# A change to a kernel

A Trainium2 kernel in Tile. Each change is traced through the code before it is run; then its result is given, and at the end why.

## The inputs

From the reference program:

~~~python
D_MODEL = 1024
BATCH = 1
SEQ = 512
DEPTH = 1
ATT_HEADS = 8
ATT_KV_HEADS = 2
ATT_HEAD_DIM = 128
ATT_GROUP = ATT_HEADS // ATT_KV_HEADS
ROPE_THETA = 500000.0
ROPE_FRACTION = 4
IDX_HEADS = 4
IDX_DIM = 64
TOPK_MAX = 256
Q_BLOCK = 128
SSM_EXPAND = 2
SSM_D_INNER = SSM_EXPAND * D_MODEL
SSM_HEAD_DIM = 64
SSM_HEADS = SSM_D_INNER // SSM_HEAD_DIM
SSM_GROUPS = 4
SSM_STATE = 128
SSM_CONV = 4
SSM_CHUNK = 128
N_BRANCHES = 2
EPS = 1e-6
ATT_Q_DIM = ATT_HEADS * ATT_HEAD_DIM
ATT_KV_DIM = ATT_KV_HEADS * ATT_HEAD_DIM
ATT_ROT_DIM = ATT_HEAD_DIM // ROPE_FRACTION
IDX_ROT_DIM = IDX_DIM // ROPE_FRACTION
SSM_CONV_DIM = SSM_D_INNER + 2 * SSM_GROUPS * SSM_STATE
IN_SPLITS = (ATT_Q_DIM, ATT_KV_DIM, ATT_KV_DIM, ATT_Q_DIM, IDX_HEADS * IDX_DIM, IDX_DIM, IDX_HEADS,
             SSM_D_INNER, SSM_CONV_DIM, SSM_HEADS, N_BRANCHES * D_MODEL)
IN_DIM = sum(IN_SPLITS)
CHUNK = 64
ATTN_HEAD_DIM = 64
ATTN_WIDTH = D_MODEL // 2
ATTN_HEADS = ATTN_WIDTH // ATTN_HEAD_DIM
def setup_inputs(seed=0):
    out = dict(first_inputs(seed))
    for name, value in second_inputs(seed + 1).items():
        if name != "x":
            out[name + "_2"] = value
    return out
def setup_inputs(seed=0):
    import zlib
    import numpy as np
    out = dict(_drawn_inputs(seed))
    spreads = {}
    factors = {'ada_b': 5.642,
     'q_norm_g': 8.0,
     'k_norm_g': 8.0,
     'idx_k_ln_g': 8.0,
     'idx_k_ln_b': 8.0,
     'conv_b': 8.0,
     'd_skip': 4.357,
     'ssm_norm_g': 2.681,
     'norm1_gain_2': 7.149,
     'attn_q_gain_2': 8.0,
     'attn_k_gain_2': 8.0,
     'attn_out_gain_2': 64.0,
     'dn_a_log_2': 3.39,
     'dn_out_gain_2': 22.613,
     'norm2_gain_2': 38.056,
     'peer_query_gain_2': 36.248,
     'attn_rel_bias_2': 4.335}
    for name, (base, spread) in spreads.items():
        noise = np.random.default_rng([zlib.crc32(name.encode()), seed]).standard_normal(out[name].shape)
        drawn = base * np.exp(spread * noise) if base else spread * noise
        out[name] = jnp.asarray(drawn.astype(out[name].dtype))
    for name, factor in factors.items():
        out[name] = (out[name] * factor).astype(out[name].dtype)
    return out
~~~

## The kernel

This version passes the check below. Parts that the changes do not touch are left out, as marked.

~~~python
from contextlib import ExitStack
import numpy as np
import concourse.bass as bass
import concourse.tile as tile
from concourse import mybir
F32 = mybir.dt.float32
F32R = mybir.dt.float32r
F16 = mybir.dt.float16
I32 = mybir.dt.int32
I16 = mybir.dt.int16
U32 = mybir.dt.uint32
AF = mybir.ActivationFunctionType
OP = mybir.AluOpType
AX = mybir.AxisListType
PSUM = bass.MemoryType.PSUM
DRAM = bass.MemoryType.DRAM
P = 128
T = 512
NT = 4
EPS = 1e-6
class Kernel:
# ... lines 22 to 27 left out
    def t(self, pool, shape, dt=F32, tag=None, bufs=None):
        self.n += 1
        kw = {}
        if bufs is not None:
            kw["bufs"] = bufs
        return pool.tile(shape, dt, tag=tag, name=f"{tag}_{self.n}", **kw)
# ... lines 34 to 37 left out
    def split(self, src, hi, lo, scale=None, eng=None):
        nc = self.nc
        eng = eng or nc.vector
# ... lines 41 to 46 left out
    def wload(self, src, eng=None):
        n = 1
        for s in src.shape[1:]:
            n *= s
        raw = self.t(self.wp, [P, 1024], F32, "wr", 4)[:, :n]
        hi = self.t(self.wp, [P, 1024], F32R, "wh", 3)[:, :n]
        lo = self.t(self.wp, [P, 1024], F32R, "wl", 3)[:, :n]
        self.nc.sync.dma_start(raw, src.rearrange("p a b -> p (a b)"))
        self.split(raw, hi, lo, eng=eng)
        b = src.shape[2]
        return hi.rearrange("p (a b) -> p a b", b=b), lo.rearrange("p (a b) -> p a b", b=b)
    def mm3(self, ps, ah, al, bh, bl, first, last):
        mm = self.nc.tensor.matmul
        mm(ps, ah, bh, start=first, stop=False)
        mm(ps, ah, bl, start=False, stop=False)
        self.mm = mm(ps, al, bh, start=False, stop=last)
    def gemm_t(self, src, kb, rhs, ps=None, eng=None):
        if ps is None:
            ps = self.t(self.pg, [P, T], F32, "g")
        for k0 in range(0, kb, 8):
            wh, wl = self.wload(src[:, k0:k0 + 8, :], eng)
            for k in range(8):
# ... lines 69 to 75 stand in the diff
            for t in range(NT):
                for k in range(2):
                    hh, hl = rhs[k0 + k]
                    tt = slice(t * P, t * P + P)
                    f, l = k0 + k == 0, k0 + k == 7
                    mm = self.nc.tensor.matmul
# ... lines 82 to 87 stand in the diff
        if narrow:
            r = []
            for x in parts:
                p = self.t(self.pa, [P, T], F32, "a")[:, :NT]
                for t in range(NT):
                    nc.tensor.matmul(p[:, t:t + 1], x[:, t * P:t * P + P], self.ones[:, 0:1], start=True, stop=True)
                r.append(p)
            return r
        p = self.t(self.pa, [P, T], F32, "a")
# ... lines 97 to 104 left out
    def rstd_bcast(self, pool, ss, scale, tag, narrow=False, mid=None):
        nc = self.nc
        ss = self.colsum(pool, tag, ss, narrow)
        sh = [P, NT, P]
# ... lines 109 to 118 left out
        ss = ss if isinstance(ss, list) else [ss]
        n = ss[0].shape[1]
        v = self.t(pool, [P, n], F32, tag + "_v")
        nc.vector.tensor_scalar(v, ss[0], scale, EPS, op0=OP.mult, op1=OP.add)
# ... lines 123 to 125 left out
        nc.gpsimd.tensor_tensor(r, v, self.mhalf.to_broadcast([P, n]), op=OP.pow)
# ... lines 127 to 131 left out
        self.ones = c("ones", [P, P])
        nc.vector.memset(self.ones, 1.0)
        self.ident = c("ident", [P, P])
        nc.gpsimd.affine_select(self.ident, self.ones, [[-1, P]], OP.is_equal, 0.0, base=0, channel_multiplier=1)
        self.tri = c("tri", [P, P])
        nc.gpsimd.affine_select(self.tri, self.ones, [[1, P]], OP.is_ge, 0.0, base=0, channel_multiplier=-1)
# ... lines 138 to 141 left out
        self.count = c("count", [P, P], F16)
        nc.gpsimd.iota(self.count, [[1, P]], base=0, channel_multiplier=0, allow_small_or_imprecise_dtypes=True)
        self.mhalf = c("mhalf", [P, 1])
# ... lines 145 to 150 left out
        nc.scalar.activation(s, c, AF.Tanh, scale=0.5)
# ... lines 152 to 159 left out
    def sq_add(self, pool, tag, x, k, n, bufs=2, acc=None, one=False):
        nc = self.nc
        if k == 0:
            self.sqa = self.t(pool, [P, T], F32, *(acc or (tag + "a", 1)))
            nc.scalar.activation(self.sqa, x, AF.Square)
            return
        sq = self.t(pool, [P, T], F32, tag, bufs)
        nc.scalar.activation(sq, x, AF.Square)
        if k < n - 1 or one:
            nc.gpsimd.tensor_add(self.sqa, self.sqa, sq)
        if k == n - 1:
            self.ss = [self.sqa] if one else [self.sqa, sq]
# ... lines 172 to 193 stand in the diff
            cp = st.enter_context(tc.tile_pool(name="cp", bufs=1))
            self.cp = cp
            self.wp = st.enter_context(tc.tile_pool(name="wp", bufs=3))
            self.pgst = ExitStack()
            self.pg = self.pgst.enter_context(tc.tile_pool(name="pg", bufs=4, space=PSUM))
            self.pa = self.pgst.enter_context(tc.tile_pool(name="pa", bufs=4, space=PSUM))
# ... lines 200 to 204 left out
    def layer1(self, st0):
        tc, nc, I = self.tc, self.nc, self.i
        cp = self.cp
        with ExitStack() as st:
            hp = st.enter_context(tc.tile_pool(name="hp", bufs=1, side="right"))
            mod = cp.tile([P, 24], F32, tag="mod1", name="mod1")
            G1 = cp.tile([P, 8], F32, tag="G1", name="G1")
            hs = [(self.t(hp, [P, T], F32R, f"hh{k}"), self.t(hp, [P, T], F32R, f"hl{k}")) for k in range(8)]
            with ExitStack() as s0:
                p0 = s0.enter_context(tc.tile_pool(name="p0", bufs=1))
                sc = self.silu_c(p0, "c_b")
                acc = p0.tile([P, 16], F32, tag="acc", name="acc1")
                xs = []
                for k in range(8):
                    x = self.t(p0, [P, T], F32, f"x{k}")
                    nc.sync.dma_start(x, I["xT"][:, k, :])
                    xs.append(x)
                ab = self.load(p0, "ada_b", [P, 24])
                ng = self.load(p0, "norm_g", [P, 8])
                self.ws = []
                def pre(k):
                    if k in (1, 2, 4, 6):
                        k0 = 2 * len(self.ws)
# ... lines 228 to 235 stand in the diff
                for k in range(8):
                    sq = self.t(p0, [P, T], F32, "nm_sq", 4)
                    nc.scalar.activation(sq, xs[k], AF.Square)
                    if k not in (0, 6):
                        nc.vector.tensor_add(sq, sq, sp)
                    if k in (5, 7):
                        ss.append(sq)
                    sp = sq
# ... lines 244 to 248 left out
            with ExitStack() as s1:
                self.ap = s1.enter_context(tc.tile_pool(name="at", bufs=1, reuse_waits="tile"))
                self.sp = s1.enter_context(tc.tile_pool(name="sp", bufs=1, reuse_waits="tile"))
                with tc.tile_pool(name="ap0", bufs=1, side="right", reuse_waits="tile") as self.ap0:
# ... lines 253 to 258 left out
                xs = self.ssd_x(0, hs)
                for g in range(4):
                    y = self.ssd_scan(g, xs)
                    zz = self.ssd_z(g, hs)
                    if g < 3:
                        xs = self.ssd_x(g + 1, hs)
                    self.ssd_gate(g, y, zz)
            self.est = ExitStack()
            self.ep = self.est.enter_context(tc.tile_pool(name="ep", bufs=1, reuse_waits="tile"))
# ... lines 268 to 287 left out
        src = ang
# ... lines 289 to 312 left out
    def att1_pre(self, hs):
        tc, nc, I = self.tc, self.nc, self.i
        ap, a0 = self.ap, self.ap0
        self.rope_tables(a0)
        G = nc.gpsimd
# ... lines 318 to 324 left out
        ps = self.gemm_n(I["w_idx"], 356, hs, G, self.ws)
# ... lines 326 to 353 left out
        ps = self.gemm_n(I["w_kv"], 512, hs)
# ... lines 355 to 370 left out
        sq = self.t(a0, [P, NT, 64], F32, "ln_sq")
        nc.vector.tensor_reduce(s, km, axis=AX.X, op=OP.add)
        nc.vector.tensor_scalar(s, s, -1.0 / 64, None, op0=OP.mult)
        sh = [P, NT, 64]
# ... lines 375 to 377 left out
        nc.vector.tensor_reduce(s2, sq, axis=AX.X, op=OP.add)
# ... lines 379 to 396 left out
        for hp in range(2):
# ... lines 398 to 404 left out
        for i in (1, 2, 3):
            N = P * (i + 1)
# ... lines 407 to 440 left out
        self.late = late
        self.pump(8)
    def pump(self, n):
        for _ in range(n):
            if self.bg:
                self.bg.pop(0)()
    def att1_head(self, h, hs):
# ... lines 448 to 450 left out
        nc.scalar.activation(tz, z, AF.Tanh, scale=0.5)
# ... lines 452 to 455 left out
        for i in range(NT):
            N = P * (i + 1)
# ... lines 458 to 463 left out
    def soft(self, s, N, bias, scale, o, vsb, nb=2):
# ... lines 465 to 471 left out
        nc.scalar.activation(pr, pr, AF.Exp, bias=nm, accum_out=sm)
# ... lines 473 to 502 left out
        nc.scalar.activation(e, e, AF.Exp, scale=-1.0)
# ... lines 504 to 513 left out
    def ssd_pre(self, hs):
        tc, nc, I = self.tc, self.nc, self.i
# ... lines 516 to 526 left out
        sh = [P, NT, 32]
# ... lines 528 to 536 left out
        for nm, lhs in (("ecum", self.tri), ("cdec", self.ones), ("dst", self.gt)):
            ps = self.t(self.pa, [P, T], F32, "a")[:, :P]
# ... lines 539 to 541 left out
            f[nm] = y
        self.ecum, self.cdec = f["ecum"], f["cdec"]
        self.dt2 = self.t(sp, sh, F32, "dt2")
# ... lines 545 to 551 stand in the diff
            self.pump(2)
            if b == 3:
                self.late()
# ... lines 555 to 563 left out
        sh = [P, 4, P]
# ... lines 565 to 573 left out
    def ssd_x(self, g, hs):
        xs = []
# ... lines 576 to 592 left out
    def ssd_scan(self, g, xs):
# ... lines 594 to 610 left out
        hh = slice(8 * g, 8 * g + 8)
        sh = [P, 8, 64]
        state = None
        def decays(c):
            ms = []
# ... lines 616 to 624 left out
        for c in range(NT):
            cc = slice(c * P, c * P + P)
            px = self.t(self.pa, [P, T], F32, "a")
# ... lines 628 to 630 left out
            xc = self.t(sp, sh, F32, "xc", 2)
            nc.vector.tensor_mul(xc, px3, self.dt[:, c, hh].unsqueeze(2).to_broadcast(sh))
            if c < NT - 1:
                xd = self.t(sp, sh, F32, "xd", 1)
                nc.vector.tensor_mul(xd, px3, self.dt2[:, c, hh].unsqueeze(2).to_broadcast(sh))
            ms, nx = nx, decays(c + 1) if c < NT - 1 else None
            if c > 0:
                po = self.t(self.pa, [P, T], F32, "a")
                nc.tensor.matmul(po, C[:, cc], state.rearrange("p h d -> p (h d)"), start=True, stop=True)
# ... lines 640 to 654 stand in the diff
                nc.tensor.matmul(pst, bn[:, c], xd.rearrange("p h d -> p (h d)"), start=True, stop=True)
                p3 = pst.rearrange("p (h d) -> p h d", h=8)
                ns = self.t(sp, sh, F32, "st", 2)
                if state is None:
                    nc.scalar.activation(ns, p3, AF.Copy)
                else:
                    nc.gpsimd.tensor_mul(ns, state, self.cdec[:, c, hh].unsqueeze(2).to_broadcast(sh))
# ... lines 662 to 674 left out
    def gate(self, m, hs, out):
        gp = self.gemm_t(self.i["w_g"][m], 8, hs)
        self.nc.scalar.activation(out, gp, AF.Tanh, scale=0.5)
    def out1(self, st, hs):
# ... lines 679 to 684 stand in the diff
            x = ehalf[m // 4][:, m % 4]
            self.gate(m, hs, x)
            half.append(x)
            self.pump(1 if m else 0)
        def parts(dram, n, tag):
            res = []
            for b in range(n):
                raw = self.t(op, [P, T], F32, "o_raw", 2)
                nc.sync.dma_start(raw, dram[b])
                hi = self.t(op, [P, T], F32R, f"{tag}h{b}")
                lo = self.t(op, [P, T], F32R, f"{tag}l{b}")
# ... lines 696 to 704 left out
        ms = []
        for m in range(8):
# ... lines 707 to 712 left out
            hi = self.t(op, [P, T], F32R, f"ph{m}")
            lo = self.t(op, [P, T], F32R, f"pl{m}")
# ... lines 715 to 718 left out
        ex = [self.t(self.ep, [P, 4, T], F32, f"e{j}") for j in range(2)]
        for m in range(8):
            x = self.t(op, [P, T], F32, "o_raw", 2)
            nc.sync.dma_start(x, I["xT"][:, m, :])
            ps = self.gemm_t(I["w_o"][m], 8, ms)
            y = ex[m // 4][:, m % 4]
            nc.vector.scalar_tensor_tensor(y, ps, self.gate1[:, m:m + 1], x, op0=OP.mult, op1=OP.add)
# ... lines 726 to 731 stand in the diff
        acc = cp.tile([P, 48], F32, tag="acc2", name="acc2")
        ab1 = self.load(pool, "ada_b", [P, 24])
        ab2 = self.load(pool, "ada_b2", [P, 48])
        cur = {}
        def blk(cname, wname, b, out, ab):
# ... lines 737 to 752 left out
    def layer2(self, st0):
        tc, nc, I = self.tc, self.nc, self.i
        cp, mod2 = self.cp, self.mod2
        with ExitStack() as st:
            lp = self.lp = st.enter_context(tc.tile_pool(name="lp", bufs=1, reuse_waits="tile"))
            G = self.load(lp, "norm1_g2", [P, 8])
            nc.vector.scalar_tensor_tensor(G, mod2[:, 8:16], 1.0, G, op0=OP.add, op1=OP.mult)
            with tc.tile_pool(name="hp2", bufs=1, side="right", reuse_waits="tile") as hp:
                hs = [(self.t(hp, [P, T], F32R, f"hh{k}"), self.t(hp, [P, T], F32R, f"hl{k}")) for k in range(8)]
                with tc.tile_pool(name="np2", bufs=1, reuse_waits="tile") as np2:
                    self.norm_mod(np2, self.x1, hs, G, mod2[:, 0:8], self.ss)
                sd = ExitStack()
                self.dk = sd.enter_context(tc.tile_pool(name="dk", bufs=1, reuse_waits="tile"))
                with tc.tile_pool(name="dp", bufs=1, reuse_waits="tile") as self.dp:
# ... lines 767 to 780 stand in the diff
                    zb = self.zb(hs)
                    for _ in scan:
                        next(band)
                        next(band)
                    for _ in band:
                        pass
                    next(zb)
# ... lines 788 to 795 left out
    def dn_pre(self, hs):
        nc, I, lp, dp = self.nc, self.i, self.lp, self.dp
# ... lines 798 to 801 left out
        ps = self.gemm_n(I["w_va0"], 264, hs)
# ... lines 803 to 805 left out
        sh = [P, NT, 4]
# ... lines 807 to 816 left out
        self.softplus(dp, x, sh, "sg_", g)
        nc.vector.scalar_tensor_tensor(g, g, -1.0, a[:, None, :].to_broadcast(sh), op0=OP.mult, op1=OP.mult)
        self.g_h, self.g_l = self.parts(dp, g, sh, "dng")
        f = {}
        for nm, lhs in (("egc", self.tri), ("egl", self.ones), ("kdf", self.gt)):
            p = self.t(self.pa, [P, T], F32, "a")[:, :16]
            nc.tensor.matmul(p, lhs, g.rearrange("p c h -> p (c h)"), start=True, stop=True)
            y = self.t(self.dk, sh, F32, "dn_" + nm)
# ... lines 825 to 841 stand in the diff
            sq = self.t(dp, [P, T], F32, "cv_t", 2)
            nc.scalar.activation(sq, o, AF.Square)
            pb = self.rstd_bcast(dp, [sq], 1.0, "qn")
            nc.vector.scalar_tensor_tensor(o, o, P ** -0.5 if b < 4 else 1.0, pb, op0=OP.mult, op1=OP.mult)
        for b in range(12):
            ps = self.gemm_t(I["w_qkv"][b], 8, hs)
# ... lines 848 to 853 left out
    def dn_tiles(self, tiles):
        self.dn = getattr(self, "dn", None) or [{} for _ in range(NT)]
        steps = [self.dn_tile(t) for t in tiles]
        while steps:
            steps = [s for s in steps if next(s, self) is not self]
            yield
    def dn_tile(self, t):
        nc, dp = self.nc, self.dp
        sh = [P, 4, P]
        V, G = nc.vector, nc.gpsimd
# ... lines 864 to 866 left out
        cc = slice(t * P, t * P + P)
# ... lines 868 to 883 left out
        U = self.t(dp, sh, F32, "U", 2)
# ... lines 885 to 894 left out
        yield
        pv = pt()
        for h in range(4):
            nc.tensor.transpose(pv[:, h], vT[h][:, cc], self.ident)
        vn = self.t(dp, sh, F32, "vn", 2)
# ... lines 900 to 907 stand in the diff
                nc.tensor.transpose(p[:, h], src[:, h], self.ident)
            nc.scalar.activation(dst, p, AF.Copy)
        yield
        flip(X, Y)
        for l in range(1, 7):
            Ub = self.t(dp, sh, F32, "Ub", 2)
            G.tensor_mul(Ub, U, self.lm[l][:, None, :].to_broadcast(sh))
            yield
# ... lines 916 to 951 left out
    def dn_scan(self):
        nc, bp, lp = self.nc, self.bp, self.lp
        sh = [P, 4, P]
        V, G = nc.vector, nc.gpsimd
# ... lines 956 to 960 left out
        for t in range(NT):
# ... lines 962 to 999 left out
            sq = self.t(bp, sh, F32, "sc_t", 1)
# ... lines 1001 to 1008 left out
    def dn_out(self):
        nc, bp, V, ons = self.nc, self.bp, self.nc.vector, self.ons
# ... lines 1011 to 1013 left out
        for h in range(4):
            p = self.t(self.pa, [P, T], F32, "a")
            for t in range(NT):
                nc.tensor.transpose(p[:, t * P:t * P + P], ons[t][:, h], self.ident)
            o = self.zzb[h]
# ... lines 1019 to 1028 stand in the diff
        nc.vector.tensor_scalar(gq[:, 0:1], gq[:, 0:1], 0.125, None, op0=OP.mult)
        sh = [P, 8, 64]
        self.aT = [self.t(self.ep, [P, 4, T], F32, f"e{j}") for j in range(2)]
        def trans(j, xs):
            for t in range(NT):
                p = self.t(self.pa, [P, T], F32, "a")
                for b in range(4):
                    nc.tensor.transpose(p[:, b * P:b * P + P],
                                        xs[t][:, 2 * b:2 * b + 2].rearrange("p h d -> p (h d)"), self.ident)
                nc.scalar.activation(self.aT[j][:, :, t * P:t * P + P], p.rearrange("p (b x) -> p b x", b=4), AF.Copy,
# ... lines 1039 to 1047 stand in the diff
            for t in range(NT):
                x = self.t(dp, sh, F32, "cv_u" if t % 2 else "cv_t", 2)
                nc.scalar.activation(x, ps[t].rearrange("p (h d) -> p h d", h=8), AF.Copy)
                sq = self.t(dp, sh, F32, "qn_d", 1)
                nc.vector.tensor_mul(sq, x, x)
                s = self.t(dp, [P, 8], F32, "bn_s", 2)
                nc.vector.tensor_reduce(s, sq, axis=AX.X, op=OP.add)
# ... lines 1055 to 1061 stand in the diff
        nc, I, lp, bp = self.nc, self.i, self.lp, self.bp
        qT, kT = self.aT
        self.oa = []
        for b in range(4):
            o = self.t(self.pa, [P, T], F32, "a")
            for j in range(2):
                h = 2 * b + j
                rows = slice(64 * j, 64 * j + 64)
                bias = self.t(bp, [P, T], F32, "bias", 2)
                nc.sync.dma_start(bias, I["rel_bias"][h])
                nc.gpsimd.memset(bias[0:64, 448:512], -1e30)
                for i in range(NT):
                    N = P * (i + 1)
# ... lines 1075 to 1087 left out
    def pair(self, pool, x, th, tl, bufs=1):
        hi, lo = self.t(pool, [P, T], F32R, th, bufs), self.t(pool, [P, T], F32R, tl, bufs)
        self.split(x, hi, lo)
        return hi, lo
    def out2(self, parts):
        nc, I = self.nc, self.i
        with self.tc.tile_pool(name="o2", bufs=1, side="right", reuse_waits="tile") as op:
# ... lines 1095 to 1097 left out
            for m in range(8):
# ... lines 1099 to 1103 left out
                self.x2.append(y)
                self.sq_add(op, "x2s", y, m, 8)
                self.pump(4)
    def peer(self, st):
        tc, nc, I = self.tc, self.nc, self.i
        cp = self.cp
# ... lines 1110 to 1117 stand in the diff
        pp = self.pp = st.enter_context(tc.tile_pool(name="pp", bufs=1, side="right", reuse_waits="tile"))
        hs = self.h2 = [(self.t(pp, [P, T], F32R, f"hh{k}"), self.t(pp, [P, T], F32R, f"hl{k}")) for k in range(8)]
        h2n = self.h2n = self.t(pp, [P, 1024], F32, "h2n")
        x2n_d = self.dr.tile([NT, P, 1024], F32, tag="x2n_d", name="x2n_d")
        g2r = self.g2r = self.t(pp, [P, 1024], F32, "g2r")
        with tc.tile_pool(name="np3", bufs=1, reuse_waits="tile") as np3:
            G = self.load(np3, "norm2_g2", [P, 8])
            nc.vector.scalar_tensor_tensor(G, mod2[:, 32:40], 1.0, G, op0=OP.add, op1=OP.mult)
            self.x2n_d = x2n_d
            def mid():
                for t in range(2):
                    self.x2_rows(np3, t)
# ... lines 1130 to 1136 left out
        with tc.tile_pool(name="pr", bufs=6, space=PSUM, reuse_waits="tile") as pr:
            self.pr = pr
            with tc.tile_pool(name="rt", bufs=1, side="right", reuse_waits="tile") as rt:
# ... lines 1140 to 1142 left out
            with tc.tile_pool(name="gb", bufs=1, side="right", reuse_waits="tile") as gb:
                self.g_build(gb)
                self.fill(L0, None)
        with tc.tile_pool(name="pu", bufs=6, space=PSUM, reuse_waits="tile") as pu, \
                tc.tile_pool(name="up", bufs=1, side="right", reuse_waits="tile") as up:
# ... lines 1148 to 1195 left out
    def routing(self, rt):
        nc, I, pp, pr = self.nc, self.i, self.pp, self.pr
        V, G = nc.vector, nc.gpsimd
        hs = self.h2
        qg = self.load(rt, "peer_q_g", [P, 2])
        keys = []
        for j in range(2):
            k = self.load(rt, f"peer_k{j}", [P, P])
            V.tensor_scalar(k, k, qg[:, j:j + 1], None, op0=OP.mult)
            keys.append(k)
# ... lines 1206 to 1221 stand in the diff
                hi, lo = hs[k + j]
                x = self.t(rt, [P, P], F32, "h2x", 2)
# ... lines 1224 to 1229 stand in the diff
        vvs = [self.t(rt, [P, 8, 2, 16], F32, f"vv{t}") for t in range(NT)]
        iis = [self.t(rt, [P, 8, 2, 16], U32, f"ii{t}") for t in range(NT)]
        qT, ready = [], []
        def best(t, hp):
            tt = slice(t * P, t * P + P)
            ps = self.t(pr, [P, T], F32, "a", 5).rearrange("p (a n) -> p a n", a=4)
            s = self.t(rt, [P, 4, P], F32, "sc", 2)
            for j in range(2):
                h = 2 * hp + j
                for k in range(2):
                    nc.tensor.matmul(ps[:, 2 * j + k], qT[2 * h + k][:, tt], keys[k], start=True, stop=True)
                nc.scalar.activation(s[:, 2 * j:2 * j + 2], ps[:, 2 * j:2 * j + 2], AF.Copy, scale=rq[:, t, h:h + 1])
            for j in range(4):
                h, k = 2 * hp + j // 2, j % 2
                v, i = vvs[t][:, h, k], iis[t][:, h, k]
                V.max(v[:, 0:8], s[:, j])
                V.max_index(i[:, 0:8], v[:, 0:8], s[:, j])
# ... lines 1247 to 1252 stand in the diff
            nc.scalar.activation(q, ps, AF.Copy)
            sq = self.t(rt, [P, T], F32, "psq", 2)
            nc.scalar.activation(sq, ps, AF.Square)
            qT.append(q)
            if ready:
                best(*ready.pop(0))
            if b == 0:
                self.rows(rt)
            if b in (1, 2):
# ... lines 1262 to 1279 stand in the diff
            cand = self.t(rt, [P, 8, 50], F32, "cand", 1)
            off = 0
            for a in range(9):
                n = 16 // (a + 1) if a < 8 else 8
                o = slice(off, off + n)
# ... lines 1285 to 1289 left out
            ts = self.t(rt, [P, 8, 16], F32, "ts", 1)
            pi_ = self.t(rt, [P, 8, 16], U32, "pi", 1)
            for h in range(8):
                c = cand[:, h]
                V.max(ts[:, h, 0:8], c)
                V.max_index(pi_[:, h, 0:8], ts[:, h, 0:8], c)
# ... lines 1296 to 1327 stand in the diff
            for m in (8, 4, 2):
                V.tensor_tensor(eq[:, :, :m], eq[:, :, :m], eq[:, :, m:2 * m], op=OP.add)
            f1 = self.t(rt, [P, 2, P], F32, "f1", 1)
            e5 = eq.rearrange("p (h k) c s -> p h k c s", k=2)
            for k in range(2):
                self.pace = V.tensor_tensor(f1[:, k].rearrange(hk, h=8), e5[:, :, k, 0], e5[:, :, k, 1], op=OP.add)
            if t != 3:
                self.gstep(2)
            self.route_end(rt, t, e, f1)
        for t in order:
# ... lines 1338 to 1344 stand in the diff
        V = nc.vector
        sh = [P, 8, 16]
        sm = self.t(rt, [P, 8], F32, "gs", 1)
        V.tensor_reduce(sm, e, axis=AX.X, op=OP.add)
        V.reciprocal(sm, sm)
        if t == 3:
            V.scalar_tensor_tensor(f1[:, 0], f1[:, 0], 128.0, f1[:, 1], op0=OP.mult, op1=OP.add)
            self.idx = self.t(pp, [P, P], U32, "idx")
# ... lines 1353 to 1362 stand in the diff
        nc.tensor.transpose(p[:, 2 * P:3 * P], e.rearrange("p h k -> p (h k)"), self.ident)
        i12 = self.t(pp, [P, 2, P], F16, f"i12_{t}")
        nc.scalar.activation(i12, p[:, :2 * P].rearrange("p (a b) -> p a b", a=2), AF.Copy)
        g = self.t(rt, [P, P], F32, "gf", 1)
        nc.scalar.activation(g, p[:, 2 * P:3 * P], AF.Copy, scale=32768.0)
        gh = self.t(pp, [P, P], F16, f"gT{t}")
        V.tensor_copy(gh, g)
        gl = self.t(pp, [P, P], F16, f"gl{t}")
# ... lines 1371 to 1393 left out
    def g_build(self, gb):
# ... lines 1395 to 1397 left out
        sh = [P, NB // 2, P, 2]
        io = self.t(gb, [P, P, 2], F16, "io", 1)
        V = nc.vector
# ... lines 1401 to 1403 left out
        for c in range(self.ND // CH):
            stage = self.t(gb, [P, P, CH], F32, "stage", 2)
            t = c * CH // P
            for j0 in range(0, CH, NB):
# ... lines 1408 to 1418 left out
                for q in range(NB // 4):
# ... lines 1420 to 1425 left out
                    nc.scalar.activation(stage[:, :, tok:tok + 4], p.rearrange("p j n -> p n j"), AF.Copy,
                                         scale=1.0 / 32768)
            for q in range(0, P, 64):
                nc.scalar.dma_start(self.g_d[c, :, q:q + 64], stage[:, q:q + 64])
    def fill(self, x, eng):
        self.fillw += x
        while self.fillw >= 1.0:
            self.fillw -= 1.0
            b = self.nd
# ... lines 1435 to 1450 stand in the diff
        nc.scalar.activation(a, ps, AF.Gelu)
        return a
    def up_block(self, b, a):
        nc, up, ND = self.nc, self.up, self.ND
        if a is None:
            a = self.t(up, [P, ND], F32, "ar", 3)
            nc.sync.dma_start(a, self.act_d[b])
        nc_ = ND // self.CH
# ... lines 1459 to 1464 left out
        hi = self.t(up, [P, ND], F32R, "gh", 3)
        lo = self.t(up, [P, ND], F32R, "gl", 3)
# ... lines 1467 to 1469 left out
    def up_mm(self, parts, acc, t, first, last):
        hi, lo, uh, ul = parts
# ... lines 1472 to 1474 left out
    def gather_steps(self):
        nc, tc, pp, I = self.nc, self.tc, self.pp, self.i
        act = self.t(pp, [P, P], F32, "gact", 1)
        w = self.t(pp, [P, P], F32, "gw", 1)
        acc = self.gacc = self.t(pp, [P, 1024], F32, "gacc", 1)
# ... lines 1480 to 1508 left out
def host_layout(inp):
# ... lines 1510 to 1514 left out
    def wt(w):
        K, N = w.shape
# ... lines 1517 to 1529 left out
    q, k, v, za, qi, ki, wi, zs, xbc, dt, gl = s
# ... lines 1531 to 1586 left out
~~~

## The check

Each version is built for the chip and then run in the instruction-level simulator with its race detector on. The run must end, and the outputs must be finite and agree with the reference within bounds. A version can fail by a data race, a semaphore race, a deadlock, NaN or inf, wrong values, a read of memory that it has not written, or a refusal by the build. The simulator fills memory that was never written with NaN and refuses most reads of bytes that still belong to an earlier tile. Tile gives a tile its slot at its first write; tiles of one tag take their slots in the order in which the code first writes them, while other ready work may be reordered; a deadlock over slots is found when the kernel is built.

## Change 1, to the kernel above

~~~diff
--- before.py
+++ after.py
@@ -69,7 +69,7 @@
                 rh, rl = rhs[k0 + k]
                 self.mm3(ps, wh[:, k], wl[:, k], rh, rl, k0 + k == 0, k0 + k == kb - 1)
         return ps
-    def gemm_n(self, src, n, rhs, eng=None, ws=()):
+    def gemm_n(self, src, n, rhs, eng=None, ws=(), mid=None):
         pss = [self.t(self.pg, [P, T], F32, "g")[:, :n] for _ in range(NT)]
         for k0 in range(0, 8, 2):
             wh, wl = ws[k0 // 2] if k0 // 2 < len(ws) else self.wload(src[:, k0:k0 + 2, :], eng)
@@ -82,6 +82,8 @@
                     mm(pss[t], hh[:, tt], wh[:, k], start=f, stop=False)
                     mm(pss[t], hh[:, tt], wl[:, k], start=False, stop=False)
                     mm(pss[t], hl[:, tt], wh[:, k], start=False, stop=l)
+                if mid and t % 2:
+                    mid()
         return pss
     def colsum(self, pool, tag, parts, narrow):
         nc = self.nc
@@ -172,22 +174,14 @@
     def norm_mod(self, pool, xs, hs, G, shift, ss, pre=None, mid=None):
         nc = self.nc
         r = self.rstd_bcast(pool, ss, 1.0 / 1024, "nm", pre is None, mid)
-        if pre is not None:
-            rp, r = r, self.t(pool, [P, T], F32, "nm_r")
-            nc.scalar.activation(r, rp, AF.Copy)
         for k in range(8):
             y = self.t(pool, [P, T], F32, "nm_y", 3)
             hi, lo = hs[k]
             if pre is not None:
-                nc.gpsimd.tensor_mul(y, xs[k], r)
                 pre(k)
-                nc.scalar.activation(y, y, AF.Identity, bias=shift[:, k:k + 1], scale=G[:, k:k + 1])
-                nc.scalar.activation(hi, y, AF.Copy)
-                (nc.gpsimd if k >= 6 else nc.vector).tensor_sub(lo, y, hi.bitcast(F32))
-            else:
-                nc.vector.scalar_tensor_tensor(y, xs[k], G[:, k:k + 1], r, op0=OP.mult, op1=OP.mult)
-                nc.scalar.activation(hi, y, AF.Identity, bias=shift[:, k:k + 1])
-                nc.vector.scalar_tensor_tensor(lo, y, shift[:, k:k + 1], hi.bitcast(F32), op0=OP.add, op1=OP.subtract)
+            nc.vector.scalar_tensor_tensor(y, xs[k], G[:, k:k + 1], r, op0=OP.mult, op1=OP.mult)
+            nc.scalar.activation(hi, y, AF.Identity, bias=shift[:, k:k + 1])
+            nc.vector.scalar_tensor_tensor(lo, y, shift[:, k:k + 1], hi.bitcast(F32), op0=OP.add, op1=OP.subtract)
     def run(self):
         tc, nc = self.tc, self.nc
         with ExitStack() as st:
@@ -228,8 +222,8 @@
                         self.ws.append(self.wload(I["w_idx"][:, k0:k0 + 2, :]))
                     self.mod_block(p0, sc, "ada_w", 8 + k, acc)
                     self.mod_block(p0, sc, "ada_w", k, acc)
-                    nc.vector.tensor_add(mod[:, k:k + 1], acc[:, k:k + 1], ab[:, k:k + 1])
-                    nc.vector.tensor_add(mod[:, 8 + k:9 + k], acc[:, 8 + k:9 + k], ab[:, 8 + k:9 + k])
+                    two = [v[:, :16].rearrange("p (a b) -> p a b", a=2)[:, :, k] for v in (mod, acc, ab)]
+                    nc.vector.tensor_add(*two)
                     nc.vector.scalar_tensor_tensor(G1[:, k:k + 1], mod[:, 8 + k:9 + k], 1.0, ng[:, k:k + 1],
                                                    op0=OP.add, op1=OP.mult)
                 ss = []
@@ -545,7 +539,7 @@
         nc.vector.tensor_mul(self.dt2, f["dst"], dt)
         self.bc = []
         for b in range(8):
-            ps = self.gemm_t(I["w_x"][16 + b], 8, hs, eng=nc.gpsimd if b >= 2 else None)
+            ps = self.gemm_t(I["w_x"][16 + b], 8, hs, eng=nc.gpsimd)
             o = self.t(sp, [P, T], F32, f"bc{b}")
             self.conv(sp, ps, cw[:, 16 + b], cb[:, 16 + b:17 + b], o)
             self.bc.append(o)
@@ -640,15 +634,17 @@
                 yo = self.t(sp, sh, F32, "yo", 1)
                 nc.vector.tensor_mul(yo, po.rearrange("p (h d) -> p h d", h=8),
                                      self.ecum[:, c, hh].unsqueeze(2).to_broadcast(sh))
+                pyo = self.t(self.pa, [P, T], F32, "a")
                 yof = yo.rearrange("p h d -> p (h d)")
+                for b in range(4):
+                    nc.tensor.transpose(pyo[:, b * P:b * P + P], yof[:, b * P:b * P + P], self.ident)
+                nc.vector.tensor_add(y[:, :, cc], y[:, :, cc], pyo.rearrange("p (b l) -> p b l", b=4))
             py = self.t(self.pa, [P, T], F32, "a")
             for b in range(4):
                 yb = py[:, b * P:b * P + P]
                 for j in range(2):
                     h = 2 * b + j
-                    nc.tensor.matmul(yb[64 * j:64 * j + 64], xc[:, h], ms[h // 4][:, h % 4], start=True, stop=c == 0)
-                if c > 0:
-                    nc.tensor.matmul(yb, yof[:, b * P:b * P + P], self.ident, start=False, stop=True)
+                    nc.tensor.matmul(yb[64 * j:64 * j + 64], xc[:, h], ms[h // 4][:, h % 4], start=True, stop=True)
             nc.vector.tensor_add(y[:, :, cc], y[:, :, cc], py.rearrange("p (b l) -> p b l", b=4))
             if c < NT - 1:
                 pst = self.t(self.pa, [P, T], F32, "a")
@@ -679,6 +675,7 @@
         tc, nc, I = self.tc, self.nc, self.i
         op = st.enter_context(tc.tile_pool(name="op", bufs=1, reuse_waits="tile"))
         self.mod_rest(op)
+        self.level_masks()
         half = []
         ehalf = [self.t(self.ep, [P, 4, T], F32, f"e{j}") for j in range(2)]
         for m in range(8):
@@ -726,6 +723,19 @@
             nc.sync.dma_start(self.x1_d[m], y)
             self.x1.append(y)
             self.sq_add(op, "o_mg", y, m, 8)
+    def level_masks(self):
+        nc = self.nc
+        self.lm = []
+        for l in range(7):
+            b = 1 << l
+            m = self.t(self.ep, [P, P], F16, f"lm{l}")
+            nc.gpsimd.memset(m, 0.0)
+            mv = m.rearrange("p (n two x) -> p n two x", two=2, x=b)[:, :, 1, :]
+            n = P // (2 * b)
+            on = self.ones[:, :64].rearrange("p (n x) -> p n x", n=n)
+            nc.gpsimd.affine_select(mv, on, [[-2 * b, n], [0, b]], OP.is_ge, 0.0, base=0, channel_multiplier=1)
+            nc.gpsimd.affine_select(mv, mv, [[2 * b, n], [0, b]], OP.is_ge, 0.0, base=b - 1, channel_multiplier=-1)
+            self.lm.append(m)
     def mod_rest(self, pool):
         nc, cp = self.nc, self.cp
         mod2 = self.mod2 = cp.tile([P, 48], F32, tag="mod2", name="mod2")
@@ -767,14 +777,16 @@
                     self.dn_pre(hs)
                     for _ in self.dn_tiles([0, 1]):
                         pass
-                    pre, tiles = self.band_pre(hs), self.dn_tiles([2, 3])
-                    for n in (3, 6):
-                        next(pre)
-                        for _ in range(n):
-                            next(tiles)
-                    for g in (pre, tiles):
-                        for _ in g:
-                            pass
+                    tiles = self.dn_tiles([2, 3])
+                    self.owed = 0.0
+                    def mid(n):
+                        self.owed += n
+                        while self.owed >= 1.0:
+                            self.owed -= 1.0
+                            next(tiles, None)
+                    self.band_pre(hs, mid)
+                    for _ in tiles:
+                        pass
                 with tc.tile_pool(name="bp", bufs=1, side="right", reuse_waits="tile") as bp:
                     self.bp = self.ap = bp
                     scan, band = self.dn_scan(), self.band()
@@ -825,17 +837,6 @@
             nc.scalar.activation(y, p.rearrange("p (c h) -> p c h", c=NT), AF.Exp)
             f[nm] = y
         self.egc, self.egl, self.kdf = f["egc"], f["egl"], f["kdf"]
-        self.lm = []
-        for l in range(7):
-            b = 1 << l
-            m = self.t(dp, [P, P], F16, f"lm{l}")
-            nc.vector.memset(m, 0.0)
-            mv = m.rearrange("p (n two x) -> p n two x", two=2, x=b)[:, :, 1, :]
-            n = P // (2 * b)
-            on = self.ones[:, :64].rearrange("p (n x) -> p n x", n=n)
-            nc.gpsimd.affine_select(mv, on, [[-2 * b, n], [0, b]], OP.is_ge, 0.0, base=0, channel_multiplier=1)
-            nc.gpsimd.affine_select(mv, mv, [[2 * b, n], [0, b]], OP.is_ge, 0.0, base=b - 1, channel_multiplier=-1)
-            self.lm.append(m)
         self.qkv = []
         def unit(b):
             o = self.qkv[b]
@@ -900,8 +901,9 @@
         nc.scalar.activation(vn, pv, AF.Copy)
         Y = self.t(dp, sh, F32, "Y", 2)
         X = self.t(dp, sh, F32, "X", 2)
-        G.tensor_mul(Y, U, self.lm[0][:, None, :].to_broadcast(sh))
-        G.tensor_sub(Y, self.ident[:, None, :].to_broadcast(sh), Y)
+        E0 = V if t < 2 else G
+        E0.tensor_mul(Y, U, self.lm[0][:, None, :].to_broadcast(sh))
+        E0.tensor_sub(Y, self.ident[:, None, :].to_broadcast(sh), Y)
         def flip(dst, src):
             p = pt()
             for h in range(4):
@@ -1019,10 +1021,10 @@
             V.scalar_tensor_tensor(o, p, gn, o, op0=OP.mult, op1=OP.mult)
             self.ob.append(o)
             yield
-    def band_pre(self, hs):
+    def band_pre(self, hs, mid):
         nc, I, lp, dp = self.nc, self.i, self.lp, self.dp
         G = nc.gpsimd
-        ps = self.gemm_n(I["w_va1"], 256, hs)
+        ps = self.gemm_n(I["w_va1"], 256, hs, mid=lambda: mid(0.5))
         for t in range(NT):
             nc.scalar.activation(self.va[:, t, 256:], ps[t], AF.Copy)
         gq = self.load(dp, "attn_qk_g", [P, 2])
@@ -1039,9 +1041,7 @@
                                      scale=gq[:, j:j + 1])
         xs = None
         for j, w in enumerate(("w_qa", "w_ka")):
-            if j:
-                yield
-            ps = self.gemm_n(I[w], 512, hs)
+            ps = self.gemm_n(I[w], 512, hs, mid=lambda: mid(0.9))
             if j:
                 trans(0, xs)
             xs = []
@@ -1055,7 +1055,6 @@
                 r = self.rstd_small(dp, s, 1.0 / 64, "bn")
                 nc.vector.tensor_mul(x, x, r.unsqueeze(2).to_broadcast(sh))
                 xs.append(x)
-        yield
         with self.tc.issue_after(self.mm.ins):
             trans(1, xs)
     def band(self):
@@ -1110,8 +1109,9 @@
         mod2 = self.mod2
         ND = self.ND = 384
         self.CH = 32
-        L0 = self.L0 = 80
+        L0 = self.L0 = 88
         self.nd = 0
+        self.ahead, self.wd = 0, []
         self.held, self.room = {}, []
         self.fillw = self.gw = 0.0
         self.act_d = self.dr.tile([L0, P, ND], F32, tag="act_d", name="act_d")
@@ -1206,16 +1206,14 @@
         iota16 = self.t(rt, [P, 16, 16], F16, "iota16")
         G.iota(iota16, [[1, 16], [0, 16]], base=0, channel_multiplier=0, allow_small_or_imprecise_dtypes=True)
         first = self.t(rt, [P, 8, P], F16, "first")
-        count = self.t(rt, [P, 8, P], F16, "count")
+        minus = self.t(rt, [P, 9, P], F16, "minus")
         off = 0
         for j in range(8):
             n = 16 // (j + 1)
             off += n
             G.memset(first[:, j], float(off))
-            G.memset(count[:, j], float(n))
-        sel = self.t(rt, [P, 8, 8], F32, "sel")
-        G.affine_select(sel, self.ones[:, :64].rearrange("p (a b) -> p a b", a=8), [[1, 8], [-1, 8]],
-                        OP.is_equal, 0.0, base=0, channel_multiplier=0)
+            G.memset(minus[:, j], -float(n))
+        G.memset(minus[:, 8], -1.0)
         def h2_rows(k):
             p = self.t(pr, [P, T], F32, "a", 5)
             for j in range(4):
@@ -1224,6 +1222,7 @@
                 nc.vector.tensor_add(x, hi.bitcast(F32)[:, self.ND:], lo.bitcast(F32)[:, self.ND:])
                 nc.tensor.transpose(p[:, j * P:j * P + P], x, self.ident)
             nc.scalar.activation(self.h2n[:, k * P:k * P + T], p, AF.Copy)
+        self.i1T, self.i2T, self.gT, self.gl = [], [], [], []
         order = (3, 0, 1, 2)
         ss = self.t(pr, [P, T], F32, "ss", 1)[:, :32].rearrange("p (t h) -> p t h", t=NT)
         rq = self.t(rt, [P, NT, 8], F32, "rq")
@@ -1247,6 +1246,15 @@
                 V.match_replace(s[:, j], v[:, 0:8], s[:, j], -3.0e38)
                 V.max(v[:, 8:16], s[:, j])
                 self.pace = V.max_index(i[:, 8:16], v[:, 8:16], s[:, j])
+        def sums(h, sq):
+            for t in range(NT):
+                nc.tensor.matmul(ss[:, t, h:h + 1], sq[:, t * P:t * P + P], self.ones[:, 0:1], start=True, stop=True)
+            if h % 2:
+                hh = slice(h - 1, h + 1)
+                v = self.t(rt, [P, NT, 2], F32, "rq_v", 2)
+                V.tensor_scalar(v, ss[:, :, hh], 1.0 / 256, EPS, op0=OP.mult, op1=OP.add)
+                G.tensor_tensor(rq[:, :, hh], v, self.mhalf.unsqueeze(2).to_broadcast([P, NT, 2]), op=OP.pow)
+                ready.extend((t, h // 2) for t in order)
         for b in range(16):
             ps = self.gemm_t(I["w_pq"][b], 8, hs, self.t(self.pd, [P, T], F32, "g"), G)
             q = self.t(rt, [P, T], F32, f"qT{b}")
@@ -1262,18 +1270,11 @@
                 h2_rows(4 * b - 4)
             if b % 2:
                 V.tensor_add(sq, sq, sp)
-                for t in range(NT):
-                    nc.tensor.matmul(ss[:, t, b // 2:b // 2 + 1], sq[:, t * P:t * P + P], self.ones[:, 0:1],
-                                     start=True, stop=True)
+                late = sq
+            elif b:
+                sums(b // 2 - 1, late)
             sp = sq
-            if b % 4 == 3:
-                hp = b // 4
-                v = self.t(rt, [P, NT, 2], F32, "rq_v", 2)
-                V.tensor_scalar(v, ss[:, :, 2 * hp:2 * hp + 2], 1.0 / 256, EPS, op0=OP.mult, op1=OP.add)
-                G.tensor_tensor(rq[:, :, 2 * hp:2 * hp + 2], v, self.mhalf.unsqueeze(2).to_broadcast([P, NT, 2]),
-                                op=OP.pow)
-                ready += [(t, hp) for t in order]
-        self.i1T, self.i2T, self.gT, self.gl = [], [], [], []
+        sums(7, late)
         def choose(t, vv, ii):
             iif = self.t(rt, [P, 256, 2], F16, "iif", 1)
             V.tensor_copy(iif, ii.rearrange("p h k n -> p (h k n)").unsqueeze(2).to_broadcast([P, 256, 2]))
@@ -1296,32 +1297,31 @@
                 V.match_replace(c, ts[:, h, 0:8], c, -3.0e38)
                 V.max(ts[:, h, 8:16], c)
                 V.max_index(pi_[:, h, 8:16], ts[:, h, 8:16], c)
-            pf = self.t(rt, [P, P], F16, "pf", 1)
+            tm = self.t(rt, [P, 2, 10, P], F16, "tm", 1)
+            pf = tm[:, 1, 9]
             V.tensor_copy(pf, pi_.rearrange("p h k -> p (h k)"))
+            V.memset(tm[:, 0, 9], 0.0)
             e = self.t(rt, [P, 8, 16], F32, "ge", 2)
             V.tensor_sub(e, ts, ts[:, :, 0:1].to_broadcast([P, 8, 16]))
             self.fill(2, G)
             sh = [P, 8, P]
-            ge = self.t(rt, [P, 2, 8, P], F16, "ge2", 1)
-            V.tensor_tensor(ge[:, 0], pf[:, None, :].to_broadcast(sh), first, op=OP.is_ge)
-            V.tensor_tensor(ge[:, 1], ge[:, 0], count, op=OP.mult)
-            for m in (4, 2, 1):
-                V.tensor_tensor(ge[:, :, :m], ge[:, :, :m], ge[:, :, m:2 * m], op=OP.add)
+            V.tensor_tensor(tm[:, 0, :8], pf[:, None, :].to_broadcast(sh), first, op=OP.is_ge)
+            V.tensor_scalar(tm[:, 0, 8], pf, -42.0, 0.0, op0=OP.add, op1=OP.max)
+            V.tensor_tensor(tm[:, 1, :9], tm[:, 0, :9], minus, op=OP.mult)
+            V.tensor_tensor(tm[:, :, 0:5], tm[:, :, 0:5], tm[:, :, 5:10], op=OP.add)
+            V.tensor_tensor(tm[:, :, 0:2], tm[:, :, 0:2], tm[:, :, 3:5], op=OP.add)
+            V.tensor_tensor(tm[:, :, 0], tm[:, :, 0], tm[:, :, 2], op=OP.add)
             ab = self.t(rt, [P, 8, 2, 16], F16, "ab", 1)
-            x = self.t(rt, [P, P], F16, "px", 1)
-            V.tensor_scalar(x, pf, -42.0, 0.0, op0=OP.add, op1=OP.max)
-            V.tensor_tensor(ge[:, 0, 0], ge[:, 0, 0], x, op=OP.add)
-            V.tensor_tensor(ge[:, 1, 0], ge[:, 1, 0], x, op=OP.add)
+            two = [tm[:, :, j].rearrange("p k (h n) -> p k h n", h=8) for j in range(2)]
+            V.tensor_tensor(ab.rearrange("p h k n -> p k h n"), two[0], two[1], op=OP.add)
             hk = "p (h k) -> p h k"
-            V.tensor_copy(ab[:, :, 0], ge[:, 0, 0].rearrange(hk, h=8))
-            V.tensor_tensor(ab[:, :, 1], pf.rearrange(hk, h=8), ge[:, 1, 0].rearrange(hk, h=8), op=OP.subtract)
             sh = [P, 16, 16, 16]
             eq = self.t(rt, sh, F16, "eq", 1)
             self.pace = V.tensor_tensor(eq, ab.rearrange("p h k n -> p (h k) n").unsqueeze(2).to_broadcast(sh),
                                         iota16[:, None].to_broadcast(sh), op=OP.is_equal)
             if t != 3:
                 self.gstep(2)
-            self.fill(2, G)
+            self.fill(3, G)
             nc.scalar.activation(e, e, AF.Exp)
             e4 = eq.rearrange("p q c (s two) -> p (q c) s two", two=2)
             V.tensor_tensor(e4, e4, iif.unsqueeze(2).to_broadcast([P, 256, 8, 2]), op=OP.mult)
@@ -1338,7 +1338,7 @@
             best(*ready.pop(0))
             if t != 3:
                 self.gstep(2)
-            self.fill(1.5, G)
+            self.fill(2, G)
             choose(t, vvs[t], iis[t])
     def route_end(self, rt, t, e, f1):
         nc, pp, pr = self.nc, self.pp, self.pr
@@ -1353,10 +1353,10 @@
             V.tensor_copy(self.idx, f1[:, 0])
             self.gate_g = self.t(pp, [P, P], F32, "gate_g")
             V.tensor_mul(self.gate_g.rearrange("p (h k) -> p h k", h=8), e, sm.unsqueeze(2).to_broadcast(sh))
-            self.fill(3, nc.gpsimd)
+            self.fill(3.5, nc.gpsimd)
             return
         V.tensor_mul(e, e, sm.unsqueeze(2).to_broadcast(sh))
-        self.fill(3, nc.gpsimd)
+        self.fill(3.5, nc.gpsimd)
         p = self.t(pr, [P, T], F32, "a", 5)
         nc.tensor.transpose(p[:, 0:P], f1[:, 0], self.ident)
         nc.tensor.transpose(p[:, P:2 * P], f1[:, 1], self.ident)
@@ -1435,16 +1435,19 @@
             if b < self.L0:
                 self.nd += 1
                 if self.room:
-                    self.held[b] = self.down(b, self.room.pop(0), eng)
+                    self.held[b] = self.down(b, self.room.pop(0), eng, 2)
                 else:
-                    self.nc.sync.dma_start(self.act_d[b], self.down(b, self.t(self.pp, [P, self.ND], F32, "act", 3), eng))
+                    self.nc.sync.dma_start(self.act_d[b], self.down(b, self.t(self.pp, [P, self.ND], F32, "act", 3), eng, 2))
     def make_room(self, st, name, n):
         pool = st.enter_context(self.tc.tile_pool(name=name, bufs=1, reuse_waits="tile"))
         self.room += [self.t(pool, [P, self.ND], F32, f"{name}{j}") for j in range(n)]
-    def down(self, b, a, eng=None):
+    def down(self, b, a, eng=None, ahead=0):
         nc, ND = self.nc, self.ND
         ps = self.t(self.pd, [P, T], F32, "g")[:, :ND]
-        wh, wl = self.wload(self.i["w_dn"][b], eng)
+        while self.ahead <= min(b + ahead, P - 1):
+            self.wd.append(self.wload(self.i["w_dn"][self.ahead], eng))
+            self.ahead += 1
+        wh, wl = self.wd.pop(0)
         for k in range(8):
             hi, lo = self.h2[k]
             self.mm3(ps, wh[:, k], wl[:, k], hi[:, :ND], lo[:, :ND], k == 0, k == 7)
~~~

### Trace

1. The diff, hunk by hunk.
 - `gemm_n` gains `mid`, called after each odd `t`: 4 values of `k0` by 2, so 8 calls.
 - `norm_mod` drops `nm_r` and both gpsimd paths; VectorE reads `r` directly.
 - `pre`: two `mod` adds become one add over [P,2] with step 8.
 - `ssd_pre`: the split goes to gpsimd for all `b`.
 - `ssd_scan`: new PSUM tile `pyo` (tag `a`), four transposes, one more add into `y`.
 - `lm0..lm6` move from `dp` to `ep`, with a gpsimd memset.
 - `layer2`/`band_pre`: the tile steps are driven from `mid`; the yields go.
 - `dn_tile`: `E0` is VectorE for t < 2.
 - `peer`: `L0` 80 to 88, new `ahead`, `wd`.
 - `routing`: `count` becomes `minus`, `sel` goes, `sums` runs one pair late, `ge2`/`pf`/`px` become `tm`, fill amounts change.
 - `down`: weights loaded up to two blocks ahead through `wload`.

2. `norm_mod`. Is `G[:, k:k+1]` read before it is written? In layer 1 `pre(k)` now stands before `nc.vector.scalar_tensor_tensor(y, xs[k], G[:, k:k+1], r, ...)`, and `pre(k)` ends by writing `G1[:, k:k+1]`; `shift` is written there too. If `r` is in PSUM, it is the only tensor input from PSUM, and the PSUM page of the Trainium skill allows one to a VectorE instruction. The gpsimd readers of `r` are gone. The [P,2] view takes columns `k` and `8+k` of `mod`, `acc` and `ab`, the same cells as the two old adds. Closed.

3. `ssd_scan`, c = 0: `po` and `pyo` do not exist, and `py` is one start/stop matmul per half. c = 1: `po` is read into `yo`, `yo` is transposed into `pyo`, `pyo` is added to `y`, then `py` is added.
 Does an accumulation group lose its bits? Every matmul into `py` is now `start=True, stop=True`, so nothing adds in PSUM, and clearing bits leaves data in place. The old `matmul(yb, yof, ident)` and the new transpose give the same block.
 Can four `a` slots lock? `po` is freed by the `yo` multiply, `pyo` by the add into `y`, and neither needs a later `a` tile. `tensor_add(y, y, pyo)` has one PSUM input. Closed.

4. Level masks. `self.level_masks()` runs in `out1` and writes `lm0..lm6` in `ep`. The same pool supplies `e0`/`e1` in `out1` and again `self.aT` in layer 2, so it is still open when `dn_tile` reads `self.lm`. Size is 7 × 256 = 1792 bytes, taken from `dp`; the total cannot be formed. All operands are in SBUF, as gpsimd needs. Closed on the printed lines.

5. `band_pre`. `mid(0.5)` eight times gives 4 steps; `mid(0.9)` eight times gives 7.2 per weight. `next(tiles, None)` tolerates exhaustion, and the rest are drained afterwards.
 Do the steps starve the open `g` tiles? The gemm's matmuls need only `hs` and weights, no data of a step. The body of `pt` is left out. `E0` uses SBUF operands on VectorE, which is legal. No fault shown.

6. `down`. `while self.ahead <= min(b + ahead, P - 1)`: at b = 0 blocks 0, 1, 2 load, three `wh` slots of 3, and block 0 is popped. At b = 1 block 3 loads and waits for block 0's slot, freed by matmuls already written. At b = 87 `ahead` becomes 90, leaving 88 and 89 in `wd`. `down(88)` with `ahead=0` loads nothing and pops 88. The FIFO matches while blocks are taken in ascending order.
 If the up phase also draws on `wh` (those lines are left out), one slot remains, and each block's matmuls release it on their own. No cycle shown.

7. The `tm` sum. Row 0 holds eight `is_ge` flags, `x`, and 0; row 1 holds the flags and `x` times `minus`, then `pf` at index 9. Index 9 of row 0 is memset, and `pf` is written first, so all ten are written before the tree.
 The tree: 0..4 += 5..9, then 0..1 += 3..4, then 0 += 2; finally index 0 plus index 1. Each of ten terms enters once. Row 0 gives flags + x; row 1 gives `pf` − Σ n·flag − x, as before. `minus` has 9 rows, all memset. The values are small integers, exact in fp16. Net growth in `rt` is 512 bytes (`tm` 5120 for 4608, `minus` 2304 for 2048, `sel` −256). Closed.

8. `sums` and the `psq` ring of 2. b = 1: `late = sq1`. b = 2: `sq2` takes the slot of `sq0`, freed by the add at b = 1; `sums(0, late)` reads `sq1`. b = 3: `sq3` takes `sq1`'s slot. Heads 0..6 come at b = 2, 4, ..., 14 and head 7 after the loop. The ring closes.

9. What of `ready`? In the loop body the order is `if ready: best(*ready.pop(0))`, and only later the block that calls `sums`. `sums` extends only for odd `h`: h = 1 at b = 4, h = 3 at b = 8, h = 5 at b = 12, h = 7 after the loop.
 Before the change, extension came at the ends of b = 3, 7, 11, 15: pops at b = 4..15 are 12, leaving exactly the four entries of hp = 3, one for each trip of `for t in order`. That agrees with the passing code.
 After it, by hand:
 - b = 4: `ready` is empty at the pop; then (3,0),(0,0),(1,0),(2,0) are added.
 - b = 5, 6, 7, 8 pop those; the end of b = 8 adds hp = 1.
 - b = 9..12 pop those; the end of b = 12 adds hp = 2.
 - b = 13, 14, 15 pop (3,2),(0,2),(1,2).
 - (2,2) is left; `sums(7, late)` adds (3,3),(0,3),(1,3),(2,3). Five remain.

10. Does anything take the extra entry? After `sums(7, late)` comes `def choose` at once, and `for t in order:` is directly followed by a single `best(*ready.pop(0))`. `ready` is a local list. So the trips run: t = 3 does `best(2,2)` then `choose(3)`; t = 0 does `best(3,3)` then `choose(0)`; t = 1 does `best(0,3)`; t = 2 does `best(1,3)`. `best(2,3)` is never called.

11. What does `choose(3, vvs[3], iis[3])` read? `best(t, hp)` is what fills `vvs[t][:, h, k]` and `iis[t][:, h, k]` for h = 2hp, 2hp+1. For t = 3, heads 6 and 7 are unfilled when `choose(3)` is written. Its first lines copy all of `ii`: `V.tensor_copy(iif, ii.rearrange("p h k n -> p (h k n)")...)`, 256 entries, 64 of which have no writer yet.
 Could Tile move `best(3,3)` ahead? It comes later in code order, so it is a write after that read and is ordered behind it. The read is of bytes its tile never wrote, in a freshly opened `rt` pool on the right side, where earlier pools stood. The same holds for heads 6 and 7 in the three following trips.

12. Weighing. Steps 2 to 8 show no fault on the printed lines; the left-out parts in steps 5 and 6 stay unproved. The short `ready` queue is certain on every schedule: the late `sums` moves each batch one block on, but the final loop still pops once per trip. The first thing met should be the integer copy from the unfilled quarter of `iis[3]`, a read of bytes its tile never wrote. NaN from `vvs[3]` through `cand` would be the next form if that copy were let through. The forecast is a refused read.

Verdict before the run: it reads memory that it has not written, or goes out of bounds (chance of passing: 4 in 100).

### Result

The version read memory that it had not written, or went out of bounds.

~~~text
RuntimeError: Attempt to read data for sbuf tensor vv3_2607_10849 (id: 2070) accessed memory that's potentially conflicting with
  - qkv2_1716_7542 (line 33, 
~~~

## Trying a fix

Steps 9 to 11 found this fault: `ready` keeps five entries for four trips. The cut message reports a read of `vv3`, the `vvs[3]` tile, over bytes tied to `qkv2`, an earlier tile. Heads 6 and 7 lack writes before `choose(3)`; one `best` call is owed.

~~~diff
--- before.py
+++ after.py
@@ -1276,4 +1276,5 @@
             sp = sq
         sums(7, late)
+        best(*ready.pop(0))
         def choose(t, vv, ii):
             iif = self.t(rt, [P, 256, 2], F16, "iif", 1)
~~~

The added call takes (2,2), and the four trips then take (3,3), (0,3), (1,3) and (2,3), each before its own `choose`, so every head of `vvs[t]` and `iis[t]` is written. It uses the existing `a` and `sc` rings and adds no space. The remaining risk is a second fault behind this one, most likely in the weights that `down` holds ahead or in the left-out up phase. That risk is moderate. Chance of passing: 80 in 100.

The patched version passed the check.

The run confirms that one added `best` call after `sums(7, late)` closes the read; the patched version was not run on a chip. It cures the fault and adds no extra order: `best(2, 2)` is issued and four entries remain for four trips. The late `sums` and the rest of the change stay. The other hunks passed only together.

## Why change 1 failed

The rule is that an item has to leave `ready` before the `choose` that reads what it writes. It comes from the code: the final loop takes one entry per trip, so it is right only when exactly four entries are left, those of hp = 3 in the order of `order`. Before the change the extensions at the ends of b = 3, 7, 11 and 15 gave that count. A chip would be harmed too: by the code, `choose` would rank leftover bytes as the scores of two heads (not run).

The trace in hindsight. The forecast of a refused read was right, and steps 9 to 11 decided it. Step 12's "The first thing met should be the integer copy" from `iis[3]` is false as to the tile, since the refused read was of `vvs[3]`. The form it names next, NaN from `vvs[3]` through `cand`, did not come either: the read of that tile was itself refused. Step 12 also calls the `ready` queue short, but it holds one entry too many; what falls short is the number of pops. Steps 5 and 6 rested on left-out lines; the patched version keeps that code and passed, so their doubts over slots are settled by the build.

To carry over. When a change makes a loop fill a work queue at a later point than before, count entries left at the loop's end and check that the drain after it still runs each item before the read that needs it.
